# A change to a kernel

A Trainium2 kernel in Tile for eight cores. Each change is traced through the code before it is run; then its result is given, and at the end why.

## The inputs

From the reference program:

~~~python
D_MODEL = 1024
BATCH = 1
SEQ = 256
DEPTH = 2
CHUNK = 64
Q_BLOCK = 128
N_A_LAYERS = DEPTH // 2
N_B_LAYERS = DEPTH - N_A_LAYERS
DIFF_HEAD_DIM = 64
DIFF_V_DIM = 2 * DIFF_HEAD_DIM
DIFF_HEADS = D_MODEL // DIFF_V_DIM
DIFF_WIDTH = DIFF_HEADS * DIFF_V_DIM
MLA_NOPE_DIM = 128
MLA_ROPE_DIM = 64
MLA_V_DIM = 128
MLA_HEADS = D_MODEL // MLA_V_DIM
MLA_Q_RANK = 384
MLA_KV_RANK = 256
ROPE_BASE = 10000.0
N_EXPERTS = 32
N_GROUPS = 8
TOP_K = 2
EXPERT_FF = 256
NORM_EPS = 1e-5
DEEPNORM_ALPHA = (2 * DEPTH) ** 0.25
DEEPNORM_BETA = (8 * DEPTH) ** -0.25
kernel_name = 'hybrid_diffattn_mla_moe_deepnorm'
_drawn_inputs = setup_float32
def setup_float32(seed: int = 0) -> dict:
    key = jax.random.key(0)
    ks = jax.random.split(key, 19)
    d = D_MODEL
    def nrm(k, shape, scale):
        return jax.random.normal(k, shape, dtype=jnp.float32) * scale
    return {
        'x': nrm(ks[0], (BATCH, SEQ, d), 1.0),
        'diff_w_qkv': nrm(ks[1], (N_A_LAYERS, d, 3 * DIFF_WIDTH), d ** -0.5),
        'diff_lambda': nrm(ks[2], (N_A_LAYERS, 4, DIFF_HEAD_DIM), 0.1),
        'diff_subln_g': 1.0 + nrm(ks[3], (N_A_LAYERS, DIFF_V_DIM), 0.01),
        'diff_w_o': nrm(ks[4], (N_A_LAYERS, DIFF_WIDTH, d), DEEPNORM_BETA * DIFF_WIDTH ** -0.5),
        'mla_w_kv_a': nrm(ks[5], (d, MLA_KV_RANK + MLA_ROPE_DIM), d ** -0.5),
        'mla_kv_norm_g': 1.0 + nrm(ks[6], (MLA_KV_RANK,), 0.01),
        'mla_w_kv_b': nrm(ks[7], (MLA_KV_RANK, MLA_HEADS * (MLA_NOPE_DIM + MLA_V_DIM)), MLA_KV_RANK ** -0.5),
        'mla_w_q_a': nrm(ks[8], (N_B_LAYERS, d, MLA_Q_RANK), d ** -0.5),
        'mla_q_norm_g': 1.0 + nrm(ks[9], (N_B_LAYERS, MLA_Q_RANK), 0.01),
        'mla_w_q_b': nrm(ks[10], (N_B_LAYERS, MLA_Q_RANK, MLA_HEADS * (MLA_NOPE_DIM + MLA_ROPE_DIM)), MLA_Q_RANK ** -0.5),
        'mla_w_o': nrm(ks[11], (N_B_LAYERS, MLA_HEADS * MLA_V_DIM, d), DEEPNORM_BETA * (MLA_HEADS * MLA_V_DIM) ** -0.5),
        'router_w': nrm(ks[12], (d, N_EXPERTS), d ** -0.5),
        'router_b': nrm(ks[13], (N_EXPERTS,), 0.01),
        'moe_w_gate': nrm(ks[14], (DEPTH, N_EXPERTS, d, EXPERT_FF), d ** -0.5),
        'moe_w_up': nrm(ks[15], (DEPTH, N_EXPERTS, d, EXPERT_FF), d ** -0.5),
        'moe_w_down': nrm(ks[16], (DEPTH, N_EXPERTS, EXPERT_FF, d), DEEPNORM_BETA * EXPERT_FF ** -0.5),
        'ln_g': 1.0 + nrm(ks[17], (DEPTH, 2, d), 0.01),
        'ln_b': nrm(ks[18], (DEPTH, 2, d), 0.01),
    }
def setup_float32(seed=0):
    import zlib
    import numpy as np
    out = dict(_drawn_inputs(seed))
    spreads = {}
    factors = {'diff_subln_g': 8.0, 'mla_kv_norm_g': 8.0, 'mla_q_norm_g': 8.0}
    for name, (base, spread) in spreads.items():
        noise = np.random.default_rng([zlib.crc32(name.encode()), seed]).standard_normal(out[name].shape)
        drawn = base * np.exp(spread * noise) if base else spread * noise
        out[name] = jnp.asarray(drawn.astype(out[name].dtype))
    for name, factor in factors.items():
        out[name] = (out[name] * factor).astype(out[name].dtype)
    return out
def setup_inputs():
    return {k: jnp.asarray(v).astype(jnp.bfloat16) for k, v in setup_float32(0).items()}
~~~

## The kernel

This version passes the check below. Parts that the changes do not touch are left out, as marked.

~~~python
import math
import numpy as np
import concourse.bass as bass
from concourse import mybir
F32 = mybir.dt.float32
BF = mybir.dt.bfloat16
F16 = mybir.dt.float16
U32 = mybir.dt.uint32
ACT = mybir.ActivationFunctionType
ALU = mybir.AluOpType
AX = mybir.AxisListType
EPS = 1e-5
ALPHA = 4.0 ** 0.25
LAM0 = 0.8 - 0.6 * math.exp(0.0)
QSCALE = 192.0 ** -0.5
GROUPS = [list(range(8))]
CAP = 64
LO, LA = 10, 14
RQ, RK = 0, 1
ISS = ((LA, 99), (99, 0))
WN = (9, 8)
MB = 4
def input_shard_spec():
    c = ("core_a", "core_b", "hbm")
    return {
        "mla_w_kv_b": (None, c),
        "mla_w_q_b": (None, None, c),
        "moe_w_gate": (None, c, None, None),
        "moe_w_up": (None, c, None, None),
        "moe_w_down": (None, c, None, None),
    }
def _rope_np():
    inv = 10000.0 ** (-np.arange(0, 64, 2, dtype=np.float64) / 64)
    ang = np.arange(256, dtype=np.float64)[None, :] * inv[:, None]
    c, s = np.cos(ang), np.sin(ang)
    return np.concatenate([c, c, -s, s], axis=0).astype(np.float32)
def kernel(tc, ins, outs):
# ... lines 38 to 50 left out
    ):
        def psB(shape=(128, 512), dtype=F32):
            return pp.tile(list(shape), dtype, name="psb", tag="B", bufs=7)
        def after(a, b, sync=True):
            kind = mybir.DependencyClass.Sync if sync else mybir.DependencyClass.NoSync
            why = mybir.DependencyReason.DATA if sync else mybir.DependencyReason.SCHED_ONLY
            tc.add_manual_dep(a.ins, b.ins.name, mybir.DependencyInfo(kind, why))
        def warm(n, dep, src=None):
            src = on512[:] if src is None else src
            w = pp.tile([128, 512], F32, name="warm", tag="W", bufs=1)
            f = src.shape[-1]
            for i in range(n):
                m = nc.tensor.matmul(w[:, 0:f], onesh[:], src, start=True, stop=True, skip_group_check=True)
                if i == 0 and dep is not None:
                    after(m, dep, dep.ins.engine != m.ins.engine)
            return m
        chain = []
        stream = []
        def issue(n=None, gate=None, window=4):
            for a in [stream.pop(0) for _ in range(len(stream) if n is None else min(n, len(stream)))]:
                d = nc.sync.dma_start(out=a[0], in_=a[1])
                if gate is not None:
                    after(d, gate)
                if len(a) == 2:
                    if len(chain) >= window:
                        after(d, chain[-window])
                    if chain:
                        after(d, chain[-1], False)
                    chain.append(d)
        onesh = wp.tile([128, 128], F16, name="onesh")
        nc.vector.memset(onesh[:], 1.0)
        onesb = wp.tile([128, 128], BF, name="onesb")
        nc.vector.memset(onesb[:], 1.0)
        ones1 = wp.tile([128, 128], F32, name="ones1")
        nc.vector.memset(ones1[:], 1.0)
        def eye(t, ones):
            nc.gpsimd.affine_select(
                out=t[:], in_=ones[:], pattern=[[1, 128]], compare_op=ALU.is_equal, fill=0.0, base=0, channel_multiplier=-1
            )
        idb = wp.tile([128, 128], BF, name="idb")
        eye(idb, onesb)
        xs = ap.tile([128, 2, 1024], BF, name="xs")
        xsrc = ins["x"][0].rearrange("(t p) d -> p t d", p=128)
        slp = wp.tile([128, 1], F32, name="slp")
        for t in range(2):
            nc.sync.dma_start(out=xs[:, t], in_=xsrc[:, t])
        wqkv = [wp.tile([128, 8, 128], BF, name=f"wqkv{j}") for j in range(3)]
        wsrc = ins["diff_w_qkv"][0].rearrange("(k p) f -> p k f", p=128)
        def load_qkv(j, c):
            nc.sync.dma_start(out=wqkv[j][:, c], in_=wsrc[:, c, bass.ds(pid_sp * 128 + j * 1024, 128)])
        load_qkv(0, slice(0, 8))
        nc.sync.dma_start(out=slp[:], in_=sloped[bass.ds(pid_sp, 1)].rearrange("o p -> p o"))
        load_qkv(1, slice(0, 4))
        load_qkv(1, slice(4, 8))
        lamt = wp.tile([1, 2, 2, 64], BF, name="lamt")
        nc.sync.dma_start(
            out=lamt[:].rearrange("p a b d -> p (a b d)"), in_=ins["diff_lambda"].rearrange("o a d -> o (a d)")
        )
        load_qkv(2, slice(0, 8))
        prow = wp.tile([96, 128], BF, name="prow")
        nc.vector.memset(prow[:], 0.0)
        lnr = wp.tile([32, 256], BF, name="lnr")
        wo = wp.tile([128, 8, 1024], BF, name="wo0", tag="wo")
        wosrc = ins["diff_w_o"][0].rearrange("(h p) d -> p h d", p=128)
        rwb = wp.tile([128, 8, 32], BF, name="rwb")
        rb = wp.tile([32, 32], BF, name="rb")
        xq = ap.tile([128, 256], BF, name="xq")
        wqa = wp.tile([128, 8, 384], BF, name="wqa")
        wkva = wp.tile([128, 8, 320], BF, name="wkva")
        csh = wp.tile([128, 32], F32, name="csh")
        c2 = wp.tile([128, 256], F32, name="c2")
        bias1 = wp.tile([128, 384], BF, name="bias1")
        wqb = wp.tile([128, 3, 192], BF, name="wqb")
        qg = wp.tile([128, 3], BF, name="qg")
        wkvb = wp.tile([128, 2, 256], BF, name="wkvb")
        moes = []
        def moe_stream(l):
            ws = [
                (
                    wp.tile([128, 8, 2, 256], BF, name=f"wgu{l}{e}", tag="wgu", bufs=MB),
                    wp.tile([128, 2, 1024], BF, name=f"wd{l}{e}", tag="wd", bufs=MB),
# ... lines 132 to 134 left out
            for e in range(4):
                for i, n in enumerate(("moe_w_gate", "moe_w_up")):
                    src = ins[n][l, e].rearrange("(c p) f -> p c f", p=128)
                    js = (slice(0, 4), slice(4, 8))
                    if l == 0 and e == 0 and i == 1:
                        js = (slice(0, 4), slice(4, 6), slice(6, 8))
                    for j in js:
                        stream.append((ws[e][0][:, j, i], src[:, j]))
            for a in range(2):
                for e in range(4):
                    src = ins["moe_w_down"][l, e].rearrange("(j p) d -> p j d", p=128)
                    c = slice(a * 512, a * 512 + 512)
                    stream.append((ws[e][1][:, :, c], src[:, :, c]))
            moes.append(ws)
# ... lines 149 to 165 left out
        for w, n in ((wqa, ins["mla_w_q_a"][0]), (wkva, ins["mla_w_kv_a"])):
            src = n.rearrange("(c p) f -> p c f", p=128)
            for j in (slice(0, 4), slice(4, 8)):
                stream.append((w[:, j], src[:, j]))
        stream += [
# ... lines 171 to 174 left out
        ]
        issue(n_wo + 7)
        idf = wp.tile([128, 128], F32, name="idf")
        eye(idf, ones1)
        idh = wp.tile([128, 128], F16, name="idh")
        nc.gpsimd.tensor_copy(out=idh[:], in_=idb[:])
        esh = wp.tile([128, 2, 32], F16, name="esh")
        nc.vector.memset(esh[:], 0.0)
        blkf = wp.tile([128, 128], F32, name="blkf")
        pick = wp.tile([32, 8, 4, 32], BF, name="pick")
        pm1 = wp.tile([128, 2], F32, name="pm1")
        nc.vector.memset(pm1[:, 0:1], 1.0)
        nc.vector.memset(pm1[:, 1:2], -1.0)
        eps3 = wp.tile([128, 3], F32, name="eps3")
# ... lines 189 to 191 left out
        ssf = wp.tile([128, 128], F32, name="ssf")
        for h in range(2):
            nc.gpsimd.tensor_tensor(out=ssf[:, h * 64 : h * 64 + 64], in0=idf[:, 0:64], in1=idf[:, 64:128], op=ALU.add)
        mhalf = wp.tile([128, 1], F32, name="mhalf")
        nc.vector.memset(mhalf[:], -0.5)
        nc.scalar.preload_act_table_set("exp_and_others")
        iota2 = wp.tile([128, 2 * CAP], F32, name="iota2")
        nc.gpsimd.iota(iota2[:], [[0, 2], [1, CAP]], base=0, channel_multiplier=0, allow_small_or_imprecise_dtypes=True)
        tri = wp.tile([128, 128], F16, name="tri")
        nc.gpsimd.affine_select(
            out=tri[:], in_=onesh[:], pattern=[[1, 128]], compare_op=ALU.is_gt, fill=0.0, base=0, channel_multiplier=-1
        )
        bias0 = wp.tile([128, 384], BF, name="bias0")
        dist = wp.tile([128, 384], F32, name="dist")
        nc.gpsimd.iota(dist[:, 0:128], [[1, 128]], base=0, channel_multiplier=-1, allow_small_or_imprecise_dtypes=True)
        nc.gpsimd.iota(dist[:, 128:384], [[1, 256]], base=-128, channel_multiplier=-1, allow_small_or_imprecise_dtypes=True)
        near = wp.tile([128, 384], F32, name="near")
        nc.vector.scalar_tensor_tensor(out=near[:], in0=dist[:], scalar=-1.0, in1=dist[:], op0=ALU.mult, op1=ALU.min)
        nc.vector.memset(bias1[:], 0.0)
        nc.vector.memset(bias1[0:64, 64:128], -1e30)
        nc.vector.memset(bias1[0:64, 320:384], -1e30)
        nc.gpsimd.memset(pick[:], 1.0)
        nc.gpsimd.affine_select(
            out=pick[:], in_=pick[:], pattern=[[-4, 8], [-1, 4], [0, 32]], compare_op=ALU.is_equal, fill=0.0, base=0, channel_multiplier=1
        )
        on512 = wp.tile([128, 512], F16, name="on512")
        nc.gpsimd.memset(on512[:], 1.0)
        warm(24, None, onesh[:])
        i32 = wp.tile([32, 4, 32], BF, name="i32")
        nc.vector.tensor_copy(out=i32[:], in_=idb[0:32, 0:32].unsqueeze(1).to_broadcast([32, 4, 32]))
        i32f2 = wp.tile([32, 4, 32], F32, name="i32f2")
        nc.gpsimd.tensor_scalar(out=i32f2[:], in0=i32[:], scalar1=2.0, scalar2=None, op0=ALU.mult)
        i16 = wp.tile([16, 8, 16], BF, name="i16")
        nc.vector.tensor_copy(out=i16[:], in_=idb[0:16, 0:16].unsqueeze(1).to_broadcast([16, 8, 16]))
# ... lines 226 to 233 left out
        xT = ap.tile([128, 8, 256], BF, name="xT")
# ... lines 235 to 242 left out
        S = [psB((128, 256)) for _ in range(4)]
        KR = [(0, 128), (128, 384)]
# ... lines 245 to 255 left out
                nc.tensor.matmul(S[2 * t + cp][:, 0 : b - a], idb[:], bias0[:, a:b], start=True, stop=False, skip_group_check=True)
        qT = ap.tile([128, 256], F32, name="qT")
        kT = ap.tile([128, 256], F32, name="kT")
        qTi = nc.scalar.mul(out=qT[:], in_=qps[:], mul=0.125)
        kTi = nc.vector.tensor_copy(out=kT[:], in_=kps[:])
        for t, (a, b) in enumerate(KR):
            for cp in range(2):
                r = slice(cp * 64, cp * 64 + 64)
                lgm = nc.tensor.matmul(
                    S[2 * t + cp][:, 0 : b - a], qT[r, t * 128 : (t + 1) * 128], kT[r, 0 : b - a], start=False, stop=True, skip_group_check=True
                )
        lprod = ap.tile([1, 2, 64], F32, name="lprod")
        nc.gpsimd.tensor_tensor(out=lprod[:], in0=lamt[:, :, 0, :], in1=lamt[:, :, 1, :], op=ALU.mult)
        lsum = ap.tile([1, 2], F32, name="lsum")
        lsi = nc.vector.tensor_reduce(out=lsum[:], in_=lprod[:], axis=AX.X, op=ALU.add)
        after(lsi, kTi, False)
        lexp = ap.tile([1, 2], F32, name="lexp")
        after(nc.scalar.activation(out=lexp[:], in_=lsum[:], func=ACT.Exp), qTi, False)
        nlam = ap.tile([1, 1], F32, name="nlam")
        nc.vector.tensor_scalar(
            out=nlam[:], in0=lexp[:, 1:2], scalar1=lexp[:, 0:1], scalar2=-LAM0, op0=ALU.subtract, op1=ALU.add
        )
        nlp = psB((128, 1))
        nlm = nc.tensor.matmul(nlp[:], ones1[0:1, :], nlam[:], start=True, stop=True)
        after(nlm, lgm, False)
        neglam = ap.tile([128, 1], F32, name="neglam")
        nc.vector.tensor_copy(out=neglam[:], in_=nlp[:])
        vp = psB((128, 2, 128))
        for t in range(2):
            for c in range(8):
                vpm = nc.tensor.matmul(
                    vp[:, t, :], xT[:, c, t * 128 : (t + 1) * 128], wqkv[2][:, c, :], start=(c == 0), stop=(c == 7)
                )
                if t == 0 and c == 0:
                    after(vpm, nlm, False)
        v0 = ap.tile([128, 2, 128], F32, name="v0")
        def bct(a, n=8):
            return a.unsqueeze(1).to_broadcast([128, n, 32])
        def bcc(a, n=8):
            return a.unsqueeze(2).to_broadcast([128, n, 32])
        def exchange(dst, src, **kw):
            with tc.collective(replica_groups=GROUPS, shared_outs=[dst], sems=1) as cc:
                (recv,) = cc.sems
                inc = cc.remote_dma_broadcast_einops(dst, src, remote_sem=recv, **kw)
                cc.wait_inc(recv, inc, acquire=[dst])
        ln_sq, ln_mm = [], []
        def ln_stats(st, mv):
            ln_mm[:] = [nc.tensor.matmul(mv[:], blkf[:], st[:], start=False, stop=True)]
            var = kp.tile([128, 1], F32, name="var")
            vi = nc.vector.tensor_scalar(
                out=var[:], in0=mv[:, 0:1], scalar1=mv[:, 1:2], scalar2=mv[:, 2:3], op0=ALU.mult, op1=ALU.add
            )
            mvs = kp.tile([128, 3], F32, name="mvs")
            after(nc.vector.tensor_copy(out=mvs[:], in_=mv[:]), vi, False)
            rstd = kp.tile([128, 1], F32, name="rstd")
            nc.gpsimd.tensor_tensor(out=rstd[:], in0=var[:], in1=mhalf[:], op=ALU.pow)
            return mvs, rstd
        def ln_z(x, ps, rinv=None):
            st = kp.tile([128, 3], F32, name="st")
            mv = psB((128, 3))
            nc.tensor.matmul(mv[:], ones1[0:1, :], eps3[0:1, :], start=True, stop=False)
            z = kp.tile([128, 256], F32, name="z")
            if rinv is None:
                nc.vector.scalar_tensor_tensor(
                    out=z[:], in0=x[:], scalar=ALPHA, in1=ps[:], op0=ALU.mult, op1=ALU.add, accum_out=st[:, 0:1]
                )
            else:
                nc.vector.scalar_tensor_tensor(
                    out=z[:], in0=ps[:], scalar=rinv[:, 0:1], in1=x[:], op0=ALU.mult, op1=ALU.add, accum_out=st[:, 0:1]
                )
            nc.gpsimd.tensor_scalar(out=st[:, 1:2], in0=st[:, 0:1], scalar1=-1.0, scalar2=None, op0=ALU.mult)
            junk = kp.tile([128, 256], F32, name="junk")
            ln_sq[:] = [nc.scalar.activation(out=junk[:], in_=z[:], func=ACT.Square, accum_out=st[:, 2:3])]
            return z, st, mv
        def ln_attn(x, ps, l, x1h):
            z, st, mv = ln_z(x, ps)
            zTp = psB((128, 8, 32))
            for j in range(2):
                ztm = nc.tensor.transpose(zTp[:, 4 * j : 4 * j + 4, :].rearrange("p q t -> p (q t)"), z[:, j:256:2], idf[:])
            warm(1, ztm, on512[:, 0:256])
            zT = kp.tile([128, 8, 32], F32, name="zT")
            nc.vector.tensor_copy(out=zT[:], in_=zTp[:])
            mvs, rstd = ln_stats(st, mv)
            L = psB((32, 32))
            for i in range(8):
                lm_ = nc.tensor.matmul(L[:], zT[:, i, :], grw[l][:, 2 * (i % 4) + i // 4, :], start=(i == 0), stop=(i == 7))
            warm(4, lm_)
            zg = kp.tile([128, 256], F32, name="zg")
            nc.vector.scalar_tensor_tensor(
                out=zg[:], in0=z[:], scalar=mvs[:, 1:2], in1=gbt[:, 0, 2 * l], op0=ALU.add, op1=ALU.mult
            )
            lg1 = kp.tile([32, 32], F32, name="lg1")
            nc.vector.scalar_tensor_tensor(
                out=lg1[:], in0=grow[l][:], scalar=mvs[0:32, 1:2], in1=L[:], op0=ALU.mult, op1=ALU.add
            )
            lg2 = kp.tile([32, 32], F32, name="lg2")
            lg2i = nc.vector.scalar_tensor_tensor(
                out=lg2[:], in0=lg1[:], scalar=rstd[0:32, 0:1], in1=brow[l][:], op0=ALU.mult, op1=ALU.add
            )
            x1h_i = nc.vector.scalar_tensor_tensor(
                out=x1h[:], in0=zg[:], scalar=rstd[:, 0:1], in1=gbt[:, 1, 2 * l], op0=ALU.mult, op1=ALU.add
            )
            after(x1h_i, lg2i, False)
            ln_sq.append(x1h_i)
            xa = ap.tile([128, 256], F32, name=f"xa{l}")
            def residual():
                zs = kp.tile([128, 256], F32, name="zs")
                nc.gpsimd.tensor_scalar(out=zs[:], in0=zg[:], scalar1=rstd[:, 0:1], scalar2=ALPHA, op0=ALU.mult, op1=ALU.mult)
                return xa, nc.gpsimd.tensor_tensor(out=xa[:], in0=zs[:], in1=gxs[l][:], op=ALU.add)
            return lg2, residual
        def ln_moe(xa, f, l, dst):
            z, st, mv = ln_z(xa, *f)
            mvs, rstd = ln_stats(st, mv)
            zg = kp.tile([128, 256], F32, name="zg")
            nc.vector.scalar_tensor_tensor(
                out=zg[:], in0=z[:], scalar=mvs[:, 1:2], in1=gbt[:, 0, 2 * l + 1], op0=ALU.add, op1=ALU.mult
            )
            nc.vector.scalar_tensor_tensor(
                out=dst[:], in0=zg[:], scalar=rstd[:, 0:1], in1=gbt[:, 1, 2 * l + 1], op0=ALU.mult, op1=ALU.add
            )
        def out_proj(zq, w, lhs):
            first = None
            for n, (h, o) in enumerate(lhs):
                for q in range(4):
                    m = nc.tensor.matmul(
                        zq[32 * q : 32 * q + 32, :], o, w[:, h, q * 256 : q * 256 + 256],
                        start=(n == 0), stop=(n == len(lhs) - 1), skip_group_check=True,
                    )
                    first = first or m
            warm(1, m)
            return first
        def moe(l, lgt, x1h, weights, residual, mid=None):
            xg = kp.tile([128, 8, 256], F16, name="xg")
            rr = kp.tile([128, 2, 8], F16, name="rr")
            rs = kp.tile([32, 8, 8], F16, name="rs")
            th = kp.tile([32, 8, 4], F32, name="rth")
            nc.scalar.activation(out=th[:].rearrange("p g e -> p (g e)"), in_=lgt[:], func=ACT.Tanh, scale=0.5)
            sel = kp.tile([32, 8, 4], F32, name="sel")
            nc.vector.scalar_tensor_tensor(out=sel[:], in0=th[:], scalar=0.5, in1=rbh[:], op0=ALU.mult, op1=ALU.add)
            hi = kp.tile([32, 8, 2], F32, name="rhi")
            pr = kp.tile([32, 8, 2], F32, name="rpr")
            lo = kp.tile([32, 8, 2], F32, name="rlo")
            nc.vector.tensor_tensor(out=hi[:], in0=sel[:, :, 0:2], in1=sel[:, :, 2:4], op=ALU.max)
            nc.vector.tensor_tensor(out=pr[:], in0=sel[:, :, 0:2], in1=sel[:, :, 2:4], op=ALU.add)
            nc.vector.tensor_tensor(out=lo[:], in0=sel[:, :, 0:2], in1=sel[:, :, 2:4], op=ALU.min)
            t1 = kp.tile([32, 8], F32, name="t1")
            nc.vector.tensor_tensor(out=t1[:], in0=hi[:, :, 0], in1=hi[:, :, 1], op=ALU.add)
            t2 = kp.tile([32, 8], F32, name="t2")
            nc.vector.tensor_tensor(out=t2[:], in0=pr[:, :, 0], in1=pr[:, :, 1], op=ALU.max)
            t3 = kp.tile([32, 8], F32, name="t3")
            nc.vector.tensor_tensor(out=t3[:], in0=hi[:, :, 0], in1=hi[:, :, 1], op=ALU.min)
            t4 = kp.tile([32, 8], F32, name="t4")
            nc.vector.tensor_tensor(out=t4[:], in0=lo[:, :, 0], in1=lo[:, :, 1], op=ALU.max)
            gs = kp.tile([32, 8], F32, name="gs")
            gsi = nc.vector.tensor_tensor(out=gs[:], in0=t1[:], in1=t2[:], op=ALU.max)
            sec = kp.tile([32, 8], F32, name="sec")
            nc.vector.tensor_tensor(out=sec[:], in0=t3[:], in1=t4[:], op=ALU.max)
            gm = kp.tile([32, 1], F32, name="gm")
            nc.vector.tensor_reduce(out=gm[:], in_=gs[:], axis=AX.X, op=ALU.max)
            pk = kp.tile([32, 8, 4], F32, name="pk")
            nc.vector.tensor_tensor(
                out=pk[:], in0=sel[:], in1=sec[:].unsqueeze(2).to_broadcast([32, 8, 4]), op=ALU.is_ge
            )
            ws = kp.tile([32, 8, 4], F32, name="ws")
            wsi = nc.vector.scalar_tensor_tensor(out=ws[:], in0=th[:], scalar=1.0, in1=pk[:], op0=ALU.add, op1=ALU.mult)
            ssum = kp.tile([32, 1], F32, name="ssum")
            nc.vector.tensor_scalar(out=rs[:, :, 4], in0=gs[:], scalar1=gm[:, 0:1], scalar2=None, op0=ALU.is_ge)
            nc.gpsimd.memset(rs[:, :, 5:8], 0.0)
            rsi = nc.vector.scalar_tensor_tensor(
                out=rs[:, :, 0:4],
                in0=gs[:].unsqueeze(2).to_broadcast([32, 8, 4]),
                scalar=gm[:, 0:1],
                in1=ws[:],
                op0=ALU.is_ge,
                op1=ALU.mult,
                accum_out=ssum[:],
            )
            issue(ISS[l][0], wsi)
            with tc.collective(replica_groups=GROUPS, shared_outs=[xg[:], rr[:]], sems=2) as cc:
                sx, sr = cc.sems
# ... lines 436 to 450 left out
            off = kp.tile([128, 2], F32, name="off")
            nc.vector.tensor_scalar(out=off[:], in0=rr[:, :, 4], scalar1=-1024.0, scalar2=1024.0, op0=ALU.mult, op1=ALU.add)
            ps_ = kp.tile([128, 2], F32, name="ps_")
            nc.vector.tensor_tensor(out=ps_[:], in0=off[:], in1=pos[:, 0:2], op=ALU.add)
            cnt = kp.tile([1, 1], mybir.dt.int32, name="cnt")
            fs = kp.tile([128, 2, 2, 2, 256], F16, name="fs")
            nc.gpsimd.memset(fs[:, 1], 0.0)
            def extra_pass():
                nc.vector.tensor_scalar(out=ps_[:], in0=ps_[:], scalar1=float(-CAP), scalar2=None, op0=ALU.add)
                pm = kp.tile([128, 2, CAP], F16, name="xpm")
                for h in range(2):
                    nc.vector.tensor_scalar(out=pm[:, h], in0=iota2[:, 0:CAP], scalar1=ps_[:, h : h + 1], scalar2=None, op0=ALU.is_equal)
                xc = kp.tile([128, 8, CAP], F16, name="xxc")
# ... lines 464 to 476 left out
                wts = kp.tile([CAP, 4], F32, name="xwt")
# ... lines 478 to 481 left out
                pt = kp.tile([CAP, 2, 128], F16, name="xpt")
                nc.scalar.copy(out=pt[:], in_=pmt[:])
                hT = kp.tile([128, 4, 2, CAP], F16, name="xhT")
                for e in range(4):
# ... lines 486 to 488 left out
                    tt = kp.tile([CAP, 256], F32, name="xtt")
                    nc.scalar.activation(out=tt[:], in_=gu[:, 0], func=ACT.Tanh, scale=0.5)
                    sl = kp.tile([CAP, 256], F32, name="xsl")
                    nc.vector.scalar_tensor_tensor(out=sl[:], in0=tt[:], scalar=1.0, in1=gu[:, 0], op0=ALU.add, op1=ALU.mult)
                    hx = kp.tile([CAP, 256], F16, name="xhx")
                    nc.vector.scalar_tensor_tensor(
# ... lines 495 to 500 left out
                yx = kp.tile([CAP, 2, 512], F16, name="xy")
# ... lines 502 to 509 left out
                for a in range(2):
                    for h in range(2):
                        fp = psB((128, 512))
                        nc.tensor.matmul(fp[:], pt[:, h], yx[:, a], start=True, stop=True)
                        dst = fs[:, a, h].rearrange("p n f -> p (n f)")
                        nc.vector.tensor_tensor(out=dst, in0=dst, in1=fp[:], op=ALU.add)
            def one_pass():
                pm = kp.tile([128, 2, 2 * CAP], F16, name="pm")
                for h in range(2):
                    nc.vector.tensor_scalar(
                        out=pm[:, h, 0:CAP], in0=iota2[:, 0:CAP], scalar1=ps_[:, h : h + 1], scalar2=None, op0=ALU.is_equal
                    )
                nc.gpsimd.tensor_copy(out=pm[:, :, CAP:], in_=pm[:, :, 0:CAP])
                xc = kp.tile([128, 8, CAP], F16, name="xc")
                for qr_ in range(4):
                    xp = psB((128, 2, CAP))
                    for cc_ in range(2):
                        for h in range(2):
# ... lines 528 to 533 left out
                            )
                    dst = xc[:, qr_ * 2 : qr_ * 2 + 2]
                    if qr_ % 2 == 0:
                        nc.vector.tensor_copy(out=dst, in_=xp[:])
                    else:
                        nc.scalar.copy(out=dst, in_=xp[:])
                warm(1, xpm, on512[:, 0:256])
                hs = kp.tile([128, 4, 2, CAP], F16, name="hs")
                def last_hs(e, su):
                    hs0 = nc.vector.tensor_tensor(out=hs[:, e], in0=su[0][:], in1=su[1][:], op=ALU.mult)
                    if e == 0:
                        rinv = kp.tile([128, 1], F32, name="rinv")
                        after(nc.vector.reciprocal(out=rinv[:], in_=rsum[:]), hs0, False)
                        rinvs.append(rinv)
                        after(nc.vector.tensor_copy(out=cnt[:], in_=pos[0:1, 2:3]), hs0, False)
                last = None
                for e in range(4):
# ... lines 551 to 559 left out
                    tt = kp.tile([128, 2, CAP], F32, name="tt", bufs=2)
                    nc.scalar.activation(out=tt[:], in_=gp[:], func=ACT.Tanh, scale=0.5)
                    if e == 0:
# ... lines 563 to 572 left out
                        wbs = kp.tile([128, 4, CAP], F32, name="wbs")
# ... lines 574 to 577 left out
                        pt = kp.tile([128, 2, 128], F16, name="pt")
                        nc.scalar.copy(out=pt[:], in_=pmt[:])
                    gw_ = kp.tile([128, 2, CAP], F32, name="gw_", bufs=2)
# ... lines 581 to 585 left out
                    sw = kp.tile([128, 2, CAP], F32, name="sw", bufs=2)
                    nc.vector.scalar_tensor_tensor(out=sw[:], in0=tt[:], scalar=1.0, in1=gw_[:], op0=ALU.add, op1=ALU.mult)
                    last = (sw, up)
                last_hs(3, last)
                ys = kp.tile([128, 512], F16, name="ys")
# ... lines 591 to 605 left out
                def scatter(a):
# ... lines 607 to 619 left out
                    for n in range(2):
                        dst = fs[:, a, :, n]
                        if n == 0 and a:
                            dve_fs.append(nc.vector.tensor_tensor(out=dst, in0=dst, in1=fp[n][:], op=ALU.add))
                        elif n == 0:
                            nc.vector.tensor_copy(out=dst, in_=fp[n][:])
                        else:
                            last_fs.append(nc.scalar.copy(out=dst, in_=fp[n][:]))
                    if a:
                        wls.append(warm((5, 7)[l], m))
# ... lines 630 to 649 left out
            scatter(1)
            issue(ISS[l][1], last_fs[1], 6)
            if mid is not None:
                mid(xai, dve_fs[0], wls[0])
            fr = kp.tile([128, 2, 2, 512], F16, name="fr")
# ... lines 655 to 674 left out
        nm = ap.tile([128, 4], F32, name="nm")
        sm = ap.tile([128, 4], F32, name="sm")
        P = ap.tile([128, 2, 384], F32, name="P")
        am = ap.tile([128, 384], F32, name="am")
        rt = ap.tile([128, 2], F32, name="rt")
        epsS = ap.tile([128, 2], F32, name="epsS")
        aT = ap.tile([128, 384], F32, name="aT")
# ... lines 682 to 689 left out
        for t, (a, b) in enumerate(KR):
# ... lines 691 to 694 left out
            nc.vector.scalar_tensor_tensor(
                out=am[:, a:b], in0=P[:, 1, a:b], scalar=rt[:, t : t + 1], in1=P[:, 0, a:b], op0=ALU.mult, op1=ALU.add
            )
            nc.vector.tensor_scalar(
# ... lines 699 to 704 left out
        par = wp.tile([128, 96], F32, name="par")
# ... lines 706 to 711 left out
        lnc = wp.tile([128, 32, 2], F32, name="lnc")
        nc.vector.tensor_copy(out=lnc[:], in_=lnp[:].rearrange("p j r -> p r j"))
        subg = wp.tile([128, 1], F32, name="subg")
        nc.vector.tensor_scalar(out=subg[:], in0=par[:, 64:65], scalar1=1.0 - LAM0, scalar2=None, op0=ALU.mult)
        oss = ap.tile([128, 2], F32, name="oss")
        orstd = ap.tile([128, 2], F32, name="orstd")
        on = ap.tile([128, 2, 128], F32, name="on")
        ojunk = ap.tile([128, 128], F32, name="ojunk")
        oTs = [psB((128, 128)) for _ in range(2)]
        ops = []
        for t in range(2):
# ... lines 723 to 725 left out
            nc.scalar.activation(out=ojunk[:], in_=op_[:], func=ACT.Square, scale=128.0 ** -0.5, accum_out=oss[:, t : t + 1])
            nc.gpsimd.tensor_tensor(out=oss[:, t : t + 1], in0=oss[:, t : t + 1], in1=epsS[:, t : t + 1], op=ALU.add)
            pw = nc.gpsimd.tensor_tensor(out=orstd[:, t : t + 1], in0=oss[:, t : t + 1], in1=mhalf[:], op=ALU.pow)
            ops.append(op_)
        osends = []
        osend = ap.tile([128, 8, 2, 32], F16, name="osend")
        warm(2, pv)
        for t in range(2):
            nc.vector.tensor_scalar(out=on[:, t], in0=ops[t][:], scalar1=orstd[:, t : t + 1], scalar2=None, op0=ALU.mult)
            tr = nc.tensor.transpose(oTs[t][:], on[:, t], idf[:])
            r = slice(4 * t, 4 * t + 4)
            oT3 = oTs[t][:].rearrange("p (s t) -> p s t", s=4)
            os_i = nc.vector.tensor_scalar(out=osend[:, r, 0, :], in0=oT3, scalar1=subg[:, 0:1], scalar2=None, op0=ALU.mult)
            oslo = nc.vector.scalar_tensor_tensor(
                out=osend[:, r, 1, :], in0=oT3, scalar=subg[:, 0:1], in1=osend[:, r, 0, :], op0=ALU.mult, op1=ALU.subtract
            )
            warm(2 if t == 0 else 4, tr)
            osends.append(os_i)
        issue(LO, osends[1])
        orecv = ap.tile([128, 8, 64], F16, name="orecv")
        exchange(orecv[:], osend[:].rearrange("p s h t -> p s (h t)"), rearrange="R p S f -> S p R f")
        gbt = wp.tile([128, 2, 4, 256], BF, name="gbt")
        gxs = []
        for l in range(2):
            for a in range(2):
                gp_ = psB((128, 2, 256))
                for i in range(2):
# ... lines 753 to 755 left out
                    if l == 0 and a == 0 and i == 0:
                        after(gm_, tr, False)
                nc.scalar.copy(out=gbt[:, a, 2 * l : 2 * l + 2], in_=gp_[:])
                if a:
                    gxs.append(wp.tile([128, 256], F32, name=f"gx{l}"))
                    nc.scalar.mul(out=gxs[l][:], in_=gp_[:, 0], mul=ALPHA)
        rbh = wp.tile([32, 8, 4], F32, name="rbh")
        nc.gpsimd.tensor_scalar(
            out=rbh[:].rearrange("p g e -> p (g e)"), in0=rb[:], scalar1=0.5, scalar2=None, op0=ALU.add
        )
        grw, grow, brow = [], [], []
        def lnc_b(o):
            return lnc[:, o : o + 4].rearrange("p q j -> p (q j)").unsqueeze(2).to_broadcast([128, 8, 32])
        def router_tables(l, pool_dep, dve_dep, pe_dep=None):
            gw = wp.tile([128, 8, 32], F32, name=f"grw{l}")
            gwi = nc.gpsimd.tensor_tensor(out=gw[:], in0=rwb[:], in1=lnc_b(l * 8), op=ALU.mult)
            after(gwi, pool_dep, False)
            bw = kp.tile([128, 8, 32], F32, name="brw")
            bwi = nc.gpsimd.tensor_tensor(out=bw[:], in0=rwb[:], in1=lnc_b(16 + l * 8), op=ALU.mult)
            after(bwi, gwi, False)
            gbs = kp.tile([128, 2, 32], F32, name="gbs")
            for a, w in enumerate((gw, bw)):
                gri = nc.vector.tensor_reduce(out=gbs[:, a], in_=w[:].rearrange("p c e -> p e c"), axis=AX.X, op=ALU.add)
                after(gri, dve_dep, False)
            rows = psB((32, 64))
# ... lines 781 to 783 left out
            rw_s = wp.tile([32, 2, 32], F32, name=f"rows{l}")
# ... lines 785 to 792 left out
        x1h = ap.tile([128, 256], F16, name="x1h")
# ... lines 794 to 796 left out
        wo1 = wp.tile([128, 8, 1024], BF, name="wo1", tag="wo")
        wosrc1 = ins["mla_w_o"][0].rearrange("(h p) d -> p h d", p=128)
        stream += [(wo1[:, h], wosrc1[:, h]) for h in range(8)]
        moe_stream(1)
        issue(7, None, 8)
        moe1 = moes[1]
        x2 = ap.tile([128, 256], F32, name="x2")
        ln_moe(xa0, f0, 0, x2)
        wkr = wp.tile([128, 8, 128], BF, name="wkr")
        wqr = wp.tile([128, 3, 128], BF, name="wqr")
        def rotate(dst, src, o, dep):
            for a, b, n in ((0, o, 64), (64, o + 32, 32), (96, o, 32)):
                after(nc.scalar.copy(out=dst[:, :, a : a + n], in_=src[:, :, b : b + n]), dep, False)
        rotate(wkr, wkva, 256, ln_sq[0])
        warm(6, ln_mm[0])
# ... lines 812 to 815 left out
        x2s = ap.tile([128, 8, 2, 32], F16, name="x2s")
# ... lines 817 to 826 left out
        for i in (3, 4, 5, 0, 1, 2):
            lt = latk[:, i - 3, :] if i >= 3 else latq[:, i, :]
            for ci in range(8):
                c = 2 * (ci % 4) + ci // 4
# ... lines 831 to 833 left out
        lk = ap.tile([128, 128], F16, name="lk")
        lqh = ap.tile([128, 3, 32], F16, name="lqh")
        lql = ap.tile([128, 3, 32], F16, name="lql")
        lr = ap.tile([128, 64], F32, name="lr")
        lrq = ap.tile([1, 32], F32, name="lrq")
        raws = []
        for lt, lx, n, c, nm_ in ((latk, lk, 2, 3, "k"), (latq, None, 3, 0, "q")):
            raw = ap.tile([128, 3, 32], F32, name="lraw" + nm_)
            lri = nc.vector.tensor_reduce(out=raw[:], in_=lt[:].rearrange("p i (h t) -> p i t h", h=2), axis=AX.X, op=ALU.add)
            if c == 0:
                after(lri, g3, False)
            raws.append(raw)
            ln = ap.tile([128, n, 32], F32, name="ln" + nm_)
            if c:
                l4 = lx[:].rearrange("p (c h t) -> p c h t", c=n, h=2)
                hi_, lo_ = l4[:, :, 0, :], l4[:, :, 1, :]
            else:
                hi_, lo_ = lqh[:], lql[:]
            nc.vector.tensor_tensor(out=ln[:], in0=raw[:, 0:n], in1=bcc(par[:, 68:70] if c else qg[:], n), op=ALU.mult)
            nc.vector.tensor_copy(out=hi_, in_=ln[:])
            g3 = nc.vector.tensor_tensor(out=lo_, in0=ln[:], in1=hi_, op=ALU.subtract)
        lsk = ap.tile([128, 2, 32], F32, name="lsk")
        lsq = ap.tile([128, 3, 32], F32, name="lsq")
        nc.scalar.activation(out=lsk[:], in_=raws[0][:, 0:2], func=ACT.Square, scale=256.0 ** -0.5)
        kcs = ap.tile([128, 32], F32, name="kcs")
        nc.gpsimd.tensor_tensor(out=kcs[:], in0=raws[0][:, 2], in1=csh[:], op=ALU.mult)
        lms = psB((128, 64))
        krm = nc.tensor.matmul(lms[:, 0:32], ssf[:], kcs[:], start=True, stop=True, skip_group_check=True)
        after(krm, lat_m, False)
        for c in range(2):
            lmk = nc.tensor.matmul(lms[:, 32:64], ones1[:], lsk[:, c], start=(c == 0), stop=(c == 1), skip_group_check=True)
        after(lmk, krm, False)
        t_rk = nc.scalar.activation(out=lr[:, 32:64], in_=lms[:, 32:64], func=ACT.Sqrt, bias=epst)
        after(t_rk, pre, False)
        t_sq2 = nc.scalar.activation(out=lsq[:], in_=raws[1][:], func=ACT.Square, scale=384.0 ** -0.5)
        after(t_rk, t_sq2, False)
        warm(2, lmk)
        lmq = psB((1, 32))
        for c in range(3):
            lmi = nc.tensor.matmul(lmq[:], ones1[:, 0:1], lsq[:, c], start=(c == 0), stop=(c == 2))
        after(lmi, lmk, False)
        t_kr = nc.scalar.copy(out=lr[:, 0:32], in_=lms[:, 0:32])
        after(t_kr, t_rk, False)
        t_rt = nc.scalar.activation(out=lrq[:], in_=lmq[:], func=ACT.Sqrt, bias=epst[0:1])
        after(t_rt, t_kr, False)
        pre2 = nc.scalar.preload_act_table_set("exp_and_others")
        after(pre2, t_rt, False)
        lrk = nc.vector.reciprocal(out=lr[:, 32:64], in_=lr[:, 32:64])
        after(lrk, g3, False)
        lrr = nc.vector.reciprocal(out=lrq[:], in_=lrq[:])
        after(lrr, lrk, False)
        S1 = [psB((128, 256)) for _ in range(2)]
        for t, (a, b) in enumerate(KR):
            b1m = nc.tensor.matmul(S1[t][:, 0 : b - a], idb[:], bias1[:, a:b], start=True, stop=False, skip_group_check=True)
            after(b1m, lmi, False)
        gk = ap.tile([128, 8, 128], F16, name="gk")
        gqh = ap.tile([128, 8, 96], F16, name="gqh")
        gql = ap.tile([128, 8, 96], F16, name="gql")
        gr = ap.tile([128, 8, 64], F32, name="gr")
        gs1 = ap.tile([1, 8, 32], F32, name="gs1")
        def u32(t):
            return t[:].rearrange("p r f -> p (r f)").bitcast(U32).rearrange("p (r f) -> p r f", r=8)
        issue(9, lrr)
        with tc.collective(replica_groups=GROUPS, shared_outs=[u32(gk), u32(gqh), u32(gql), u32(gr), u32(gs1)], sems=5) as cc:
            incs = [
                cc.remote_dma_broadcast_einops(u32(g_), l_.bitcast(U32), remote_sem=cc.sems[i], repeat="R p f -> S p R f")
                for i, (g_, l_) in enumerate(
                    (
                        (gk, lk[:]),
                        (gqh, lqh[:].rearrange("p c t -> p (c t)")),
                        (gql, lql[:].rearrange("p c t -> p (c t)")),
                        (gr, lr[:]),
                        (gs1, lrq[:]),
                    )
                )
            ]
            for i, g_ in enumerate((gk, gqh, gql, gr, gs1)):
                cc.wait_inc(cc.sems[i], incs[i], acquire=[u32(g_)])
        def lat_in(ch, part):
            if ch >= 3:
                o = (ch - 3) * 64 + part * 32
                return gk[:, :, o : o + 32]
            return (gqh, gql)[part][:, :, ch * 32 : ch * 32 + 32]
        kp1 = psB((128, 256))
        n = 0
        for ch in range(2):
            for part in range(2):
                m = nc.tensor.matmul(kp1[:], wkvb[:, ch, 0:128], lat_in(3 + ch, part), start=(n == 0), stop=(n == 3))
                n += 1
        qps1 = []
        def rows_to_cols(name, src, dep):
            cp_ = psB((128, 2))
            for r in range(8):
                m_ = nc.tensor.matmul(
                    cp_[32 * (r % 4) : 32 * (r % 4) + 32, r // 4 : r // 4 + 1], src[:, r], ones1[0:1, 0:1],
                    start=True, stop=True, skip_group_check=True,
                )
                if r == 0:
                    after(m_, dep, False)
            return cp_, ap.tile([128, 2], F32, name=name), m_
        qps1 = [psB((128, 256)) for _ in range(2)]
        for part in range(2):
            for qp, w in zip(qps1, (wqb[:, :, 0:128], wqr[:])):
                for ch in range(3):
                    qm = nc.tensor.matmul(
                        qp[:], w[:, ch, :], lat_in(ch, part), start=(part == 0 and ch == 0), stop=(part == 1 and ch == 2)
                    )
        rqp, rcq, rqm = rows_to_cols("rcq", gs1, qm)
        q1 = ap.tile([128, 256], F32, name="q1")
        q1i = nc.scalar.mul(out=q1[:], in_=qps1[0][:], mul=QSCALE)
        qr = ap.tile([128, 256], F32, name="qr")
        rcqi = nc.vector.tensor_copy(out=rcq[:], in_=rqp[:])
        qri = nc.vector.tensor_tensor(out=qr[:], in0=qps1[1][:], in1=csq, op=ALU.mult)
        ckc = ap.tile([128, 2, 8, 32], F16, name="ckc")
        for ch in range(2):
            nc.gpsimd.tensor_copy(out=ckc[:, ch], in_=lat_in(3 + ch, 0))
        k1 = ap.tile([128, 256], F32, name="k1")
        k1i = nc.vector.tensor_tensor(
            out=k1[:].rearrange("p (r t) -> p r t", r=8), in0=kp1[:].rearrange("p (r t) -> p r t", r=8), in1=gr[:, :, 32:64], op=ALU.mult
        )
        for t, (a, b) in enumerate(KR):
            q = slice(t * 128, (t + 1) * 128)
            n1m = nc.tensor.matmul(S1[t][:, 0 : b - a], q1[:, q], k1[:, 0 : b - a], start=False, stop=False, skip_group_check=True)
        def s1_rope(t):
            a, b = KR[t]
            q = slice(t * 128, (t + 1) * 128)
            return nc.tensor.matmul(
                S1[t][:, 0 : b - a], qr[:, q], gr[:, 0 : 4 * t + 4, 0:32], start=False, stop=True, skip_group_check=True
            )
# ... lines 963 to 973 left out
        v1 = ap.tile([128, 2, 128], F16, name="v1")
        nm1 = ap.tile([128, 2], F32, name="nm1")
        sm1 = ap.tile([128, 2], F32, name="sm1")
        P1 = ap.tile([128, 384], F16, name="P1")
        dg = ap.tile([128, 2, 128], F32, name="dg")
        pT = ap.tile([128, 384], F16, name="pT")
# ... lines 980 to 986 left out
        after(nc.vector.tensor_copy(out=rck[:], in_=rkp[:]), nmi, False)
        nc.vector.tensor_scalar(out=v1[:, 0], in0=vp1[:, 0], scalar1=rck[:, 0:1], scalar2=None, op0=ALU.mult)
        rsp = [psB((128, 128)) for _ in range(2)]
        rsr = ap.tile([128, 256], F32, name="rsr")
# ... lines 991 to 1006 left out
        os1 = ap.tile([128, 8, 32], F16, name="os1")
        g4 = nc.vector.tensor_tensor(out=os1[:].rearrange("p s t -> p (s t)"), in0=oT1[:], in1=rsr[:], op=ALU.mult)
        or1 = ap.tile([128, 8, 32], F16, name="or1")
        issue(6, g4, 6)
        exchange(or1[:], os1[:], rearrange="R p S f -> S p R f")
        warm(6, pv1)
        hp1 = psB((128, 256))
        out_proj(hp1, wo1, [(h, or1[:, h, :]) for h in range(8)])
        x3h = ap.tile([128, 256], F16, name="x3h")
        lg1_, res1 = ln_attn(x2, hp1, 1, x3h)
        f1, xa1 = moe(1, lg1_, x3h, moe1, res1)
        x4 = ap.tile([128, 256], BF, name="x4")
        ln_moe(xa1, f1, 1, x4)
        og = ap.tile([128, 8, 256], BF, name="og")
        with tc.collective(replica_groups=GROUPS, shared_outs=[og[32 * i : 32 * i + 32] for i in range(4)], sems=4) as cc:
            incs = []
            for i in range(4):
                r = slice(i * 32, i * 32 + 32)
                incs.append(cc.remote_dma_broadcast_einops(og[r], x4[r, :], remote_sem=cc.sems[i], repeat="R p f -> S p R f"))
            for i in range(4):
                cc.wait_inc(cc.sems[i], incs[i], acquire=[og[i * 32 : i * 32 + 32]])
        for g in range(4):
            eng = nc.sync if g % 2 == 0 else nc.scalar
            eng.dma_start(
                out=out[0].rearrange("(r t) d -> t r d", r=8)[:, :, g * 256 : (g + 1) * 256],
# ... lines 1032 to 1034 left out
~~~

## The check

Each version is built for the chip and then run in the instruction-level simulator with its race detector on. The run must end, and the outputs must be finite and agree with the reference within bounds. A version can fail by a data race, a semaphore race, a deadlock, NaN or inf, wrong values, a read of memory that it has not written, or a refusal by the build. The simulator fills memory that was never written with NaN and refuses most reads of bytes that still belong to an earlier tile. Tile gives a tile its slot at its first write; tiles of one tag take their slots in the order in which the code first writes them, while other ready work may be reordered; a deadlock over slots is found when the kernel is built. The race detector takes semaphore waits and drains, with what follows from them, as order. Queue order serves between TensorE's matmuls and transposes, except in the row-tile case below; on another engine it does not order a compute instruction's write after an earlier compute instruction's read, whatever the distance. It also counts as data races, when nothing orders them, two engines on one PSUM bank and 32-partition quadrant, reads included; two matmuls from different row tiles of one tiling mode into one bank and quadrant; and two Pool instructions in which different Q7 cores both read or both write the same 16 partitions, the cores being counted from each operand's start partition. A wait on an engine's compute instruction covers its earlier compute instructions. Most reads of SBUF or PSUM bytes last written under another tensor's name are refused, padding included.

## Change 1, to the kernel above

~~~diff
--- before.py
+++ after.py
@@ -308,7 +308,7 @@
             mvs = kp.tile([128, 3], F32, name="mvs")
             after(nc.vector.tensor_copy(out=mvs[:], in_=mv[:]), vi, False)
             rstd = kp.tile([128, 1], F32, name="rstd")
-            nc.gpsimd.tensor_tensor(out=rstd[:], in0=var[:], in1=mhalf[:], op=ALU.pow)
+            nc.gpsimd.tensor_scalar(out=rstd[:], in0=var[:], scalar1=-0.5, scalar2=None, op0=ALU.pow)
             return mvs, rstd
         def ln_z(x, ps, rinv=None):
             st = kp.tile([128, 3], F32, name="st")
@@ -370,9 +370,10 @@
             nc.vector.scalar_tensor_tensor(
                 out=zg[:], in0=z[:], scalar=mvs[:, 1:2], in1=gbt[:, 0, 2 * l + 1], op0=ALU.add, op1=ALU.mult
             )
-            nc.vector.scalar_tensor_tensor(
-                out=dst[:], in0=zg[:], scalar=rstd[:, 0:1], in1=gbt[:, 1, 2 * l + 1], op0=ALU.mult, op1=ALU.add
-            )
+            for c in (slice(0, 128), slice(128, 256)) if l == 0 else (slice(0, 256),):
+                nc.vector.scalar_tensor_tensor(
+                    out=dst[:, c], in0=zg[:, c], scalar=rstd[:, 0:1], in1=gbt[:, 1, 2 * l + 1, c], op0=ALU.mult, op1=ALU.add
+                )
         def out_proj(zq, w, lhs):
             first = None
             for n, (h, o) in enumerate(lhs):
@@ -893,7 +894,7 @@
         gs1 = ap.tile([1, 8, 32], F32, name="gs1")
         def u32(t):
             return t[:].rearrange("p r f -> p (r f)").bitcast(U32).rearrange("p (r f) -> p r f", r=8)
-        issue(9, lrr)
+        issue(8, lrr)
         with tc.collective(replica_groups=GROUPS, shared_outs=[u32(gk), u32(gqh), u32(gql), u32(gr), u32(gs1)], sems=5) as cc:
             incs = [
                 cc.remote_dma_broadcast_einops(u32(g_), l_.bitcast(U32), remote_sem=cc.sems[i], repeat="R p f -> S p R f")
~~~

### Trace

1. The diff, in order.
- `ln_stats`: the Pool `tensor_tensor` pow with `mhalf` becomes a Pool `tensor_scalar` pow with immediate -0.5. It touches `rstd` [128,1] and `var` [128,1], both SBUF F32.
- `ln_moe`: the last Vector op is split into columns 0:128 and 128:256 for l == 0, and stays whole (0:256) for l == 1. It touches `dst`, `zg`, `gbt` and `rstd`.
- `issue(9, lrr)` becomes `issue(8, lrr)`. It touches the list `stream`, the chain of loads, and the time at which one load is issued.

2. Is pow with an immediate legal on Pool, and does it have the right operand order? `tensor_scalar` computes in0 op scalar, so the result is var ** -0.5, the same as `in1=mhalf` gave. The kernel already runs Pool `tensor_scalar` with immediates (`st[:, 1:2]`, `i32f2`, `rbh`), and ALU.pow already runs on Pool through `tensor_tensor`. Input and output are SBUF, so the ban on PSUM is kept. Whether Pool takes pow in the scalar form the Trainium skill does not say; no printed line contradicts it. The instruction carries `op0` only, with `scalar2=None`, as its neighbours do.

3. Does `mhalf` still have a writer and a reader? It is set by `nc.vector.memset(mhalf[:], -0.5)` and still read by the `orstd` pow. Nothing reads it unwritten. The new pow reads one tensor fewer; its wait on `var` from Vector remains.

4. Is `rstd` finite? `var` is the mean times the negated mean plus the mean square with eps, unchanged. Pow on both forms gives a finite value for a positive base. Precision is fp32 in both.

5. The split in `ln_moe`, l = 0: `c` = 0:128, then 128:256. The Python expression `for c in (A, B) if l == 0 else (C,)` parses as a conditional over the iterable. `dst[:, c]` on x2 [128,256] F32 gives [128,128]; `zg[:, c]` gives the same. `gbt` is [128,2,4,256]; `gbt[:, 1, 2 * l + 1, c]` at l = 0 is index 1, columns c, giving [128,128]. At l = 1 index 3, 0:256, equals the old operand. Together the halves cover 256 columns, each once.

6. Two Vector instructions run back to back with two SBUF inputs, `zg` and `gbt`. All start at partition 0, as does `rstd`, so the quadrant hang clause is not met. The halves write disjoint bytes and read no output of each other, so nothing between them needs order.

7. Who reads x2? The TensorE transposes that feed the x2s casts, in the partly hidden lines 812 to 826, and later `ln_attn(x2, hp1, 1, x3h)`. Tile tracks dependences by tile access, so a reader of the whole waits for both halves. Do the later manual deps refer to the removed instruction? `ln_moe` returned nothing before and returns nothing now, so no handle is lost. Deps such as `ln_sq[0]` and `ln_mm[0]` are set in `ln_z` and `ln_stats` and are untouched.

8. `issue(8, lrr)`: does some load go missing? By then `stream` holds 8 wo1 entries plus moe_stream(1): 4 experts × 2 × 2 = 16 gate/up and 8 down entries, 24 in all, though lines 132 to 134 and the earlier leftovers are not printed. Of the layer-1 group of 32, `issue(7, None, 8)` takes 7 if the stream was empty. Then 8 go out where 9 went, giving 15 rather than 16; `issue(6, g4, 6)` gives 21; `ISS[1] = (99, 0)` in `moe(1)` takes all the rest, 11 instead of 10.

9. Must wo1 be issued before `out_proj(hp1, wo1, ...)`? Its 8 entries lead the group. ISS[0] is (14, 99), and its 99 flushes the older stream at `issue(ISS[l][1], last_fs[1], 6)`, before the new entries are appended. So 7 + 8 = 15 covers wo1's eight. An entry read before it is issued would be a read of bytes that its own tile has not written; here wo1 is complete at 15.

10. Are weights for moe1 read before the flush? `issue(ISS[l][0], wsi)` with 99 is traced before the expert matmuls of `one_pass`, so all wgu and wd writes precede their reads in program order. The displaced entry is number 16, a gate/up slice.

11. Slots: tags `wgu` and `wd` have bufs = 4, and the layer-1 tiles reuse the layer-0 slots. First writes follow stream order, and all gate/up entries precede down entries. Entry 16 is 16 − 8 = the eighth gate/up slice, the last of expert 1 (4 slices each), so no tile's first write moves. Does a gate cycle arise? The displaced load now follows `g4`, which descends from the latents exchange and needs no moe1 weight. The later displaced loads are gated by `wsi`, also free of moe1 weights. No cycle.

12. The window dep: `after(d, chain[-window])` with 4, 6 or 8 points to earlier loads only, so it is acyclic.

13. Semaphores: collectives are unchanged. The forecast is a pass. The riskiest new access is the Pool `tensor_scalar` pow, supported by the existing Pool immediates and the existing Pool pow; next the delayed loads, closed by the 99 in `ISS[1]`.

Verdict before the run: it passes the check (chance of passing: 88 in 100).

### Result

The version was refused by the build.

~~~text
AssertionError: tensor_scalar on nc.gpsimd: op0=pow and op1=bypass must each be one of bypass, add, subtract, mult, max, min, is_equal, is_gt, is_ge, is_le, is_lt, the Pool engine's TENSOR_SCALAR op set (neuron-cc: NCC_IXCG966 "Instruction engine check failed (Pool)"; a bit-vector op pair is a Vector-engine-only form there, NCC_IBIR766). not_equal and the bit-vector ops run on nc.vector.tensor_scalar; divide, pow, mod and abs_max on neither engine's tensor_scalar
~~~

## Trying a fix

Step 2 of the trace raised the point and settled it the wrong way: it allowed pow in the scalar form. The message says op0=pow, with op1=bypass from scalar2=None, is outside the Pool engine's tensor_scalar op set, and on neither engine's tensor_scalar. The rstd line set it off; ALU.pow with mhalf as in1 is the form already accepted.

~~~diff
--- before.py
+++ after.py
@@ -309,5 +309,5 @@
             after(nc.vector.tensor_copy(out=mvs[:], in_=mv[:]), vi, False)
             rstd = kp.tile([128, 1], F32, name="rstd")
-            nc.gpsimd.tensor_scalar(out=rstd[:], in0=var[:], scalar1=-0.5, scalar2=None, op0=ALU.pow)
+            nc.gpsimd.tensor_tensor(out=rstd[:], in0=var[:], in1=mhalf[:], op=ALU.pow)
             return mvs, rstd
         def ln_z(x, ps, rinv=None):
~~~

The patched line is the tensor_tensor pow of the passing kernel, so the refusal goes away, and no other printed tensor_scalar uses pow. The split in ln_moe and issue(8, lrr) stay. Their risk is what the build refusal may have hidden: the halves write disjoint columns of x2, and the delayed load, number 16 of its group, is still issued after g4, before its readers in moe(1). That risk is small. Chance of passing: 93 in 100.

The patched version passed the check.

The run confirms the cause: with the `tensor_tensor` pow back, the version builds and passes, though it was not run on a chip. The patch cures the fault and gives up only the immediate exponent. The split in `ln_moe` and `issue(8, lrr)` passed together with it, neither tested alone. "number 16 of its group" takes `stream` to be empty beforehand, a guess at left-out lines. On that count it is also not the only delayed load: number 22 moves from `issue(6, g4, 6)` to the issue gated by `wsi` in `moe(1)`.

## Why change 1 failed

The rule comes from the build's message: an ALU op is allowed per instruction form, so pow in Pool's `tensor_tensor` does not make it legal in `tensor_scalar`, and moving the line to Vector's `tensor_scalar` would not help. Before the change, the exponent came from the tile `mhalf`, filled by `nc.vector.memset(mhalf[:], -0.5)`, so the pow went out as the form that the build accepts, as it still does for `orstd`.

On a chip. The build refuses this version, so no program exists and nothing reaches a chip.

The trace in hindsight. Step 2 went wrong. It asked whether pow with an immediate is legal on Pool and joined two separate facts: Pool `tensor_scalar` runs with immediates, and "ALU.pow already runs on Pool through `tensor_tensor`". That assumes one op set for both instruction forms. It also leaned on "no printed line contradicts it", which shows no rule either way. The Pool `tensor_scalar` calls printed in the kernel before the change (`st[:, 1:2]`, `i32f2`, `rbh`, `zs`) use only mult and add. Both Pool pows printed there use `tensor_tensor`, fed by the tile `mhalf`, which holds nothing but the constant -0.5. A tile kept where an immediate would be simpler was the clue.

Step 4 repeated the error: its "Pow on both forms" and "Precision is fp32 in both" describe a Pool `tensor_scalar` pow that the build does not allow. Step 13 then rested the pass on step 2, although it rightly named this instruction as the riskiest.

Step 9 holds on what is printed: the 99 of `ISS[0]` takes up to 99 older entries before the layer-1 entries are appended, and 7 + 8 = 15 then covers the eight of wo1. That the stream was empty by then is likely but not shown in full, since some lines that fill it and the call of `moe` for layer 0 are left out. The patched version keeps `issue(8, lrr)` and passed. Steps 1 and 10 count one displaced load, but by the counts of step 8 there are two: 16, and 22, since 7 + 9 + 6 = 22 became 7 + 8 + 6 = 21. Number 22 is the second gate/up slice of expert 3, so it is no tile's first write either.

To carry over. When a change moves an ALU op to another instruction form or another engine, check that op against the set of the new form on that engine: divide, pow, mod and abs_max are in neither engine's `tensor_scalar` set, and not_equal and the bit-vector ops are in Vector's only. A constant held in a tile where an immediate would do is a reason to suspect such a limit.
